# A change to a kernel

A Trainium2 kernel in Tile for eight cores. Each change is traced through the code before it is run; then its result is given, and at the end why.

## The inputs

From the reference program:

~~~python
D_MODEL = 1024
BATCH = 1
SEQ = 1024
DEPTH = 1
MEM_LEN = 256
RET_HEADS = 8
RET_DK = 64
RET_DV = 64
RET_CHUNK = 128
RET_WIDTH = RET_HEADS * RET_DV
RET_THETA_BASE = 10000.0
DIFF_HEADS = 4
DIFF_DQK = 64
DIFF_DV = 2 * DIFF_DQK
DIFF_WIDTH = DIFF_HEADS * DIFF_DV
Q_BLOCK = 128
MIX_WIDTH = RET_WIDTH + DIFF_WIDTH
RET_QK_COLS = RET_HEADS * RET_DK
DIFF_QK_COLS = DIFF_HEADS * 2 * DIFF_DQK
IN_SIZES = (RET_QK_COLS, RET_QK_COLS, RET_WIDTH, RET_WIDTH, DIFF_QK_COLS, DIFF_QK_COLS, DIFF_WIDTH)
IN_COLS = 2 * RET_QK_COLS + 2 * RET_WIDTH + 2 * DIFF_QK_COLS + DIFF_WIDTH
XATTN_HEADS = 4
XATTN_DH = D_MODEL // XATTN_HEADS
FFN_HIDDEN = -(-(8 * D_MODEL) // (3 * 256)) * 256
EPS = 1e-6
kernel_name = "hymba_retention_diffattn_memxattn_swiglu"
_drawn_inputs = setup_float32
def setup_float32(seed: int = 0) -> dict:
    key = jax.random.key(0)
    ks = jax.random.split(key, 24)
    f32 = jnp.float32
    def w(k, shape, fan_in):
        return jax.random.normal(k, shape, f32) * (fan_in ** -0.5)
    def gain(k, shape):
        return 1.0 + 0.02 * jax.random.normal(k, shape, f32)
    L = DEPTH
    return {
        "x": jax.random.normal(ks[0], (BATCH, SEQ, D_MODEL), f32),
        "mem": jax.random.normal(ks[1], (BATCH, MEM_LEN, D_MODEL), f32),
        "norm_mix": gain(ks[2], (L, D_MODEL)),
        "w_in": w(ks[3], (L, D_MODEL, IN_COLS), D_MODEL),
        "diff_q_gain": gain(ks[4], (L, DIFF_DQK)),
        "diff_k_gain": gain(ks[5], (L, DIFF_DQK)),
        "diff_lambda": 0.1 * jax.random.normal(ks[6], (L, 4, DIFF_DQK), f32),
        "diff_subln": gain(ks[7], (L, DIFF_DV)),
        "group_scale": gain(ks[8], (L, MIX_WIDTH)),
        "w_out": w(ks[9], (L, MIX_WIDTH, D_MODEL), MIX_WIDTH),
        "norm_x": gain(ks[10], (L, D_MODEL)),
        "norm_mem": gain(ks[11], (L, D_MODEL)),
        "xq": w(ks[12], (L, D_MODEL, D_MODEL), D_MODEL),
        "xkv": w(ks[13], (L, D_MODEL, 2 * D_MODEL), D_MODEL),
        "xq_gain": gain(ks[14], (L, XATTN_DH)),
        "xk_gain": gain(ks[15], (L, XATTN_DH)),
        "xo": w(ks[16], (L, D_MODEL, D_MODEL), D_MODEL),
        "norm_ffn": gain(ks[17], (L, D_MODEL)),
        "w_gate": w(ks[18], (L, D_MODEL, FFN_HIDDEN), D_MODEL),
        "w_up": w(ks[19], (L, D_MODEL, FFN_HIDDEN), D_MODEL),
        "w_down": w(ks[20], (L, FFN_HIDDEN, D_MODEL), FFN_HIDDEN),
    }
def setup_float32(seed=0):
    import zlib
    import numpy as np
    out = dict(_drawn_inputs(seed))
    spreads = {}
    factors = {'diff_q_gain': 6.183,
     'diff_k_gain': 5.316,
     'diff_subln': 5.216,
     'group_scale': 4.805,
     'norm_x': 8.0,
     'norm_mem': 8.0,
     'xq_gain': 8.0,
     'xk_gain': 8.0,
     'norm_ffn': 13.698}
    for name, (base, spread) in spreads.items():
        noise = np.random.default_rng([zlib.crc32(name.encode()), seed]).standard_normal(out[name].shape)
        drawn = base * np.exp(spread * noise) if base else spread * noise
        out[name] = __import__('jax').numpy.asarray(drawn.astype(out[name].dtype))
    for name, factor in factors.items():
        out[name] = (out[name] * factor).astype(out[name].dtype)
    return out
def setup_inputs():
    return {k: jnp.asarray(v).astype(jnp.bfloat16) for k, v in setup_float32(0).items()}
~~~

## The kernel

This version passes the check below. Parts that the changes do not touch are left out, as marked.

~~~python
import numpy as np
import ml_dtypes
import concourse.bass as bass
import concourse.tile as tile
from concourse import mybir
F32, F32R, F16, BF16 = mybir.dt.float32, mybir.dt.float32r, mybir.dt.float16, mybir.dt.bfloat16
ACTF = mybir.ActivationFunctionType
ALU = mybir.AluOpType
AX = mybir.AxisListType
EPS = 1e-6
ALL = ("core_a", "core_b", "hbm")
def input_shard_spec():
# ... lines 13 to 18 left out
def _tables():
# ... lines 20 to 26 left out
    tab = np.zeros((8, 64, 4, 1024), np.float64)
    for h in range(8):
        lg = np.log1p(-(2.0 ** (-5.0 - h)))
        gq = np.exp(lg * (pos - 512))
        gk = np.exp(-lg * (pos - 512)) * 64 ** -0.5
        tab[h, :, 0], tab[h, :, 1] = c * gq, c * gk
        tab[h, :, 2], tab[h, :, 3] = s * gq, s * gk
    return tab.astype(ml_dtypes.bfloat16)
def _consts():
    i = np.arange(128)
    ident = np.eye(128)
    blk = np.zeros((128, 128))
    for m in range(64):
        blk[(m + 32) % 64, m] = 1.0
    blk[64:, 64:] = 1.0 / 64
    bias = np.where(i[None, :] > i[:, None], -1e30, 0.0)
    m01 = (i[:, None] <= i[None, :]).astype(np.float64)
    return np.stack([ident, blk, bias, m01], 1).astype(ml_dtypes.bfloat16)
def kernel(tc, ins, outs):
    nc = tc.nc
    out = outs[0]
# ... lines 48 to 54 stand in the diff
    V, S, P, GP, SP = nc.vector, nc.scalar, nc.tensor, nc.gpsimd, nc.sync
    pid = SP.partition_id()
    from contextlib import ExitStack
    with ExitStack() as es:
        es.enter_context(tc.manual_schedule())
        pool = es.enter_context(tc.sbuf_pool(name="sb", bufs=1))
        wk = es.enter_context(tc.sbuf_pool(name="wk", bufs=2))
# ... lines 62 to 74 stand in the diff
            w = mm_tile()
            for _ in range(n):
                P.matmul(w[:], lhsT=id_b, rhs=cst[:].rearrange("p a b -> p (a b)"), start=True, stop=True)
        def gate(dst, src):
            GP.tensor_copy(out=dst, in_=src)
        x_own = T([128, 1024], BF16, "x_own")
        SP.dma_start(out=x_own[:], in_=ins["x"][0, :, :])
        gmr = E([8, 128], BF16, "gmr")
        S.dma_start(out=gmr[:], in_=ins["norm_mix"][0, :].rearrange("(a b) -> a b", b=128))
        cst = T([128, 4, 128], BF16, "cst")
# ... lines 85 to 98 stand in the diff
                 (192, 2560, 64, pid * 64), (256, 1024, 64, pid * 64),
                 (320, 3072, 128, (pid // 2) * 128), (448, 1536, 64, pid * 64)]
        def load_win(sel):
# ... lines 102 to 107 stand in the diff
        diff_r = T([128, 8, 128], F16, "diff_r")
        h2T = hT
        a_r1 = T([128, 8, 256], BF16, "a_r1")
        a_r2 = T([128, 8, 96], BF16, "a_r2")
        OC = [(0, 256), (256, 256), (512, 256), (768, 256)]
        ybuf = hT[:].rearrange("p a b c -> p (a b c)").bitcast(BF16)
        y_all = [ybuf[:, 8 * c0:8 * c0 + 8 * n].rearrange("p (r n) -> p r n", n=n) for c0, n in OC]
        shared = [hT, kv_all, ret_r, diff_r, a_r1, a_r2]
        cc = es.enter_context(tc.collective(replica_groups=G, shared_outs=[t[:] for t in shared], sems=20))
        sem_i = iter(cc.sems)
        def bcast(dst, src, **kw):
# ... lines 119 to 126 stand in the diff
            S.activation(out=r[:], in_=ss, func=ACTF.Ln, bias=epsb[:], scale=1.0 / n)
            S.activation(out=r[:], in_=r[:], func=ACTF.Exp, scale=-0.5)
            return r
# ... lines 130 to 140 stand in the diff
        V.scalar_tensor_tensor(out=jx, in0=x_own[:, 512:1024], scalar=1.0, in1=x_own[:, 512:1024], op0=ALU.mult, op1=ALU.mult,
                               accum_out=ssx[:, 1:2])
        sx = T([128, 1], F32, "sx")
        V.tensor_tensor(out=sx[:], in0=ssx[:, 0:1], in1=ssx[:, 1:2], op=ALU.add)
        rx = rstd_of(sx[:], 1024, "rx")
# ... lines 146 to 151 stand in the diff
            for k in range(4):
                P.transpose(tp[:, k, :], xn[:, 512 * hh + 128 * k:512 * hh + 128 * k + 128], id_h[:])
            for k in range(4):
                kk = 4 * hh + k
                if hh == 0:
                    V.tensor_scalar(out=hT_own[:, kk, :], in0=tp[:, k, :], scalar1=gmix[:, kk:kk + 1], scalar2=None, op0=ALU.mult)
                else:
                    S.activation(out=hT_own[:, kk, :], in_=tp[:, k, :], func=ACTF.Copy, scale=gmix[:, kk:kk + 1])
        for k0, k1 in ((0, 2), (4, 6), (2, 4), (6, 8)):
            bcast(hT[:, k0:k1, :, :], hT_own[:, k0:k1, :], repeat="R p k f -> S p k R f")
# ... lines 162 to 178 stand in the diff
        wgu1 = T([128, 8, 2, 256], BF16, "wgu1")
        wgu2 = T([128, 8, 2, 96], BF16, "wgu2")
        def load_w(t, name, j):
            SP.dma_start(out=t[:, 2 * j:2 * j + 2, :], in_=ins[name][0, 256 * j:256 * j + 256, :].rearrange("(k p) c -> p k c", p=128))
        for j in range(4):
            load_w(w_out, "w_out", j)
        for j in range(4):
            load_w(xq, "xq", j)
        id_r = T([128, 128], F32R, "id_r")
# ... lines 188 to 212 stand in the diff
            U = E([128, 512], F32R, "U", bufs=2)
            dr = E([128, 512], F32, "dr", bufs=2)
# ... lines 215 to 253 stand in the diff
        P.transpose(g_ps[:], gr[:, :], cst[0:64, 0, 0:64])
        gains = T([128, 64], F32, "gains")
        V.tensor_copy(out=gains[:], in_=g_ps[:])
        gnx, gnm, gnf, ggrp = (gains[:, 8 * i:8 * i + 8] for i in range(4))
# ... lines 258 to 278 stand in the diff
            if sp is None:
                sp = s_tile()
            for c in range(0, n, 512):
                w = min(512, n - c)
                last = c + w == n
                P.matmul(sp[:, c:c + w], lhsT=QD[:, 128 * i:128 * i + 128], rhs=KT[:, c:c + w], start=True, stop=not last)
                if last:
                    P.matmul(sp[:, n - 128:n], lhsT=id_b, rhs=bias_b, start=False, stop=True)
            nm = E([128, 1], F32, "nm", bufs=3)
            V.tensor_reduce(out=nm[:], in_=sp[:, 0:n], axis=AX.X, op=ALU.max, negate=True)
            pr = E([128, 1024], F16, "pr", bufs=3)
            l = E([128, 1], F32, "l", bufs=4)
            S.activation(out=pr[:, 0:n], in_=sp[:, 0:n], func=ACTF.Exp, bias=nm[:], accum_out=l[:])
            dst_[i] = [pr, l]
        def db(i):
            pr, l = dst_[i]
            pp_ = mm_tile((128, 8, 128), F16)
            for j in range(i + 1):
                P.transpose(pp_[:, j, :], pr[:, 128 * j:128 * j + 128], id_h[:])
# ... lines 298 to 304 stand in the diff
            ops = mm_tile((128, 128))
            for j in range(i + 1):
                P.matmul(ops[:], lhsT=pt[:, j, :], rhs=vsb[:, j, 64:192], start=(j == 0), stop=(j == i))
            S.activation(out=diff_s[:, i, :], in_=ops[:], func=ACTF.Copy, scale=rl[:])
# ... lines 309 to 327 stand in the diff
                for m in range(n + 1):
                    P.matmul(rp[:, n, :], lhsT=krow[:, m, :], rhs=vsb[:, m, 0:64], start=(m == 0), stop=(m == n))
            S.activation(out=rs[0:64, :, :], in_=rp[0:64, :, :], func=ACTF.Copy)
        def ret_o():
            op_ = mm_tile((128, 8, 64))
            for n in range(8):
                P.matmul(op_[:, n, :], lhsT=stm[:, n, :], rhs=vsb[:, n, 0:64], start=True, stop=(n == 0))
                if n > 0:
                    P.matmul(op_[:, n, :], lhsT=QR[:, 128 * n:128 * n + 128], rhs=rs[:, n - 1, :], start=False, stop=True)
            sq = rgc
            S.activation(out=sq[:], in_=op_[:], func=ACTF.Square)
            o1 = E([128, 8, 64], F32, "o1")
            V.tensor_tensor(out=o1[:], in0=op_[:], in1=sg[:], op=ALU.mult)
            R["o"], R["sq"] = o1, sq
        def ret_fin():
            so = E([128, 8], F32, "so")
            V.tensor_reduce(out=so[:], in_=R["sq"][:], axis=AX.X, op=ALU.add)
            ro = rstd_of(so[:], 64, "ro", 8)
            R["ro"] = ro
        def ret_send():
            V.tensor_tensor(out=ret_s[:], in0=R["o"][:], in1=R["ro"][:].unsqueeze(2).to_broadcast([128, 8, 64]), op=ALU.mult)
            bcast(ret_r[:], ret_s[:], rearrange="R p S f -> S p R f")
        def sigmoid_gate():
            e = rgc
            S.activation(out=e[:], in_=rgc[:], func=ACTF.Exp, scale=-1.0)
            S.activation(out=e[:], in_=e[:], func=ACTF.Ln, bias=1.0)
            S.activation(out=e[:], in_=e[:], func=ACTF.Exp, scale=-1.0)
            GP.tensor_tensor(out=sg[:], in0=e[:], in1=vsb[:, :, 192:256], op=ALU.mult)
# ... lines 356 to 364 left out
        def memory_kv():
# ... lines 366 to 372 left out
            kvp = mm_tile()
            for b in range(2):
                for k in range(8):
                    P.matmul(kvp[:, 256 * b:256 * b + 256], lhsT=mT[:, k, 128 * b:128 * b + 128], rhs=xg[:, k, :], start=(k == 0), stop=(k == 7))
            R["kvp"] = kvp
        def memory_kv2():
            rm, kvp = R["rm"], R["kvp"]
            kvr = L([128, 2, 256], F32, "kvr")
            for b in range(2):
                S.activation(out=kvr[:, b, :], in_=kvp[:, 256 * b:256 * b + 256], func=ACTF.Copy, scale=rm[:, b:b + 1])
            ssk = T([128, 2], F32, "ssk")
            for b in range(2):
                S.activation(out=junk[:, 0:256], in_=kvr[:, b, :], func=ACTF.Square, accum_out=ssk[:, b:b + 1])
            rk_ = rstd_of(ssk[:], 256, "rk_", 2)
            kn = L([128, 2, 256], F16, "kn")
            for b in range(2):
# ... lines 389 to 394 stand in the diff
                    P.transpose(ktp[:, dh, 128 * b:128 * b + 128], kn[:, b, 128 * dh:128 * dh + 128], id_h[:])
            kv_own = T([128, 512], F16, "kv_own")
            V.scalar_tensor_tensor(out=kv_own[:], in0=ktp[:].rearrange("p a b -> p (a b)"), scalar=flag[:, 0:1], in1=vraw[:],
                                   op0=ALU.mult, op1=ALU.add)
# ... lines 399 to 466 stand in the diff
            P.transpose(mp[:, k, :], ret_r[:, 2 * k:2 * k + 2, :].rearrange("p a b -> p (a b)"), id_h[:])
        for k in range(4):
            V.tensor_scalar(out=mixT[:, k, :], in0=mp[:, k, :], scalar1=ggrp[:, k:k + 1], scalar2=None, op0=ALU.mult)
        memory_kv()
        gate(wgu1[0:1, 0, 0, 0:1], diff_r[0:1, 0, 0:1])
        for i, k in enumerate(("w_gate", "w_up")):
            src = ins[k][0, :, :].rearrange("(k p) c -> p k c", p=128)
            SP.dma_start(out=wgu1[:, :, i, :], in_=src[:, :, 0:256])
            SP.dma_start(out=wgu2[:, :, i, :], in_=src[:, :, 256:352])
        early.__exit__(None, None, None)
# ... lines 477 to 495 stand in the diff
            else:
                V.scalar_tensor_tensor(out=jd[:, 1, :], in0=dd[:, h, :], scalar=1.0, in1=dd[:, h, :], op0=ALU.mult, op1=ALU.mult,
                                       accum_out=sd[:, h:h + 1])
        rd = rstd_of(sd[:], 128, "rd", 4)
        for h in range(4):
            V.tensor_scalar(out=dn[:, h, :], in0=dd[:, h, :], scalar1=rd[:, h:h + 1], scalar2=None, op0=ALU.mult)
        mps = [mm_tile((128, 2, 128), F16) for _ in range(2)]
        for h in range(4):
            P.transpose(mps[h // 2][:, h % 2, :], dn[:, h, :], id_h[:])
        for h in range(2):
# ... lines 506 to 539 stand in the diff
            gate(wd1[0:1, 2 * r, 0:1], on)
# ... lines 541 to 552 stand in the diff
            qn = L([128, 256], F16, "qn", bufs=2)
            V.tensor_scalar(out=qn[:], in0=qp[:], scalar1=rq[:], scalar2=None, op0=ALU.mult)
            X["q", h] = qn
        def xT(h):
            qtp = mm_tile((128, 2, 128), F16)
            for d in range(2):
                P.transpose(qtp[:, d, :], X["q", h][:, 128 * d:128 * d + 128], id_h[:])
            qT = L([128, 2, 128], F16, "qT", bufs=2)
            for d in range(2):
                V.tensor_scalar(out=qT[:, d, :], in0=qtp[:, d, :], scalar1=gqk[:, d:d + 1], scalar2=None, op0=ALU.mult)
            X["qT", h] = qT
        def xS(h):
            sp = mm_tile((128, 256))
            for d in range(2):
                P.matmul(sp[:], lhsT=X["qT", h][:, d, :], rhs=kv_all[:, h, 256 * d:256 * d + 256], start=(d == 0), stop=(d == 1))
            nm = L([128, 1], F32, "xnm", bufs=2)
            V.tensor_reduce(out=nm[:], in_=sp[:], axis=AX.X, op=ALU.max, negate=True)
# ... lines 570 to 572 left out
            X["p", h] = pr, l
        def xU(h):
            pr, l = X["p", h]
            rl = L([128, 1], F32, "xrl", bufs=2)
            V.reciprocal(rl[:], l[:])
            pn = L([128, 256], F16, "xpn", bufs=2)
            V.tensor_scalar(out=pn[:], in0=pr[:], scalar1=rl[:], scalar2=None, op0=ALU.mult)
            ptp = mm_tile((128, 2, 128), F16)
            for d in range(2):
                P.transpose(ptp[:, d, :], pn[:, 128 * d:128 * d + 128], id_h[:])
            pT = L([128, 2, 128], F16, "xpT", bufs=2)
            V.tensor_copy(out=pT[:], in_=ptp[:])
            X["pT", h] = pT
        def xV(h):
            otp = mm_tile((128, 2, 128))
            for dv in range(2):
                for kb in range(2):
# ... lines 590 to 627 stand in the diff
        S.preload_act_table(ACTF.Silu)
        for k0, k1 in ((0, 2), (4, 6), (2, 4), (6, 8)):
            bcast(h2T[:, k0:k1, :, :], h2own[:, k0:k1, :], repeat="R p k f -> S p k R f")
        warm(10)
        a1 = L([128, 8, 256], BF16, "a1")
        a2 = L([128, 8, 96], BF16, "a2")
        aT = L([128, 22, 128], BF16, "aT")
        def glu(gp, at, b, n):
            sl = T([128, 256], F32, "sl", p=wk)
            S.activation(out=sl[:, 0:n], in_=gp[:, 0:n], func=ACTF.Silu)
            V.tensor_tensor(out=at[:, b, :], in0=gp[:, n:2 * n], in1=sl[:, 0:n], op=ALU.mult)
        def a_transpose(c0, src, n):
            tpa = mm_tile((128, 8, 128), BF16)
            flat = src[:].rearrange("p a b -> p (a b)")
            for c in range(n):
                o = 128 * (c0 % 16 + c)
                P.transpose(tpa[:, c, :], flat[:, o:o + 128], id_b)
            V.tensor_copy(out=aT[:, c0:c0 + n, :], in_=tpa[:, 0:n, :])
        gps = [mm_tile() for _ in range(4)]
        for ki, k in enumerate(KORD):
            for b in range(4):
                P.matmul(gps[b][:], lhsT=h2T[:, k, b, :], rhs=wgu1[:, k, :, :].rearrange("p a b -> p (a b)"), start=(ki == 0), stop=(ki == 7))
        for b in range(4):
            glu(gps[b][:], a1, b, 256)
        for r in range(6, 8):
            load_wd1(r, a1[0:1, 0, 0:1])
        for r in range(8):
            q0, row, left = 96 * r, 352 * r + 256, 96
            while left:
                c, p0 = q0 // 128, q0 % 128
                n = min(left, 128 - p0)
# ... lines 659 to 665 stand in the diff
        bcast(a_r1[:], a1[:], rearrange="R p S f -> S p R f")
        for b in range(8):
            gp = mm_tile()
            for k in range(8):
                P.matmul(gp[:, 0:192], lhsT=h2T[:, k, b, :], rhs=wgu2[:, k, :, :].rearrange("p a b -> p (a b)"), start=(k == 0), stop=(k == 7))
            glu(gp[:], a2, b, 96)
            if b in (5, 7):
                a_transpose(4 * b - 20, a_r1, 8)
        bcast(a_r2[:], a2[:], rearrange="R p S f -> S p R f")
        ob = out[0, :, :].rearrange("(r p) c -> p r c", p=128)
        for i, (c0, n) in enumerate(OC):
            dp = mm_tile((128, n))
            for k in range(22):
# ... lines 679 to 681 left out
                P.matmul(dp[:], lhsT=aT[:, k, :], rhs=w, start=(k == 0), stop=(k == 21))
# ... lines 683 to 686 left out
~~~

## The check

Each version is built for the chip and then run in the instruction-level simulator with its race detector on. The run must end, and the outputs must be finite and agree with the reference within bounds. A version can fail by a data race, a semaphore race, a deadlock, NaN or inf, wrong values, a read of memory that it has not written, or a refusal by the build. The simulator fills memory that was never written with NaN and refuses most reads of bytes that still belong to an earlier tile. Tile gives a tile its slot at its first write; tiles of one tag take their slots in the order in which the code first writes them, while other ready work may be reordered; a deadlock over slots is found when the kernel is built. The race detector takes semaphore waits and drains, with what follows from them, as order. Queue order serves between TensorE's matmuls and transposes, except in the row-tile case below; on another engine it does not order a compute instruction's write after an earlier compute instruction's read, whatever the distance. It also counts as data races, when nothing orders them, two engines on one PSUM bank and 32-partition quadrant, reads included; two matmuls from different row tiles of one tiling mode into one bank and quadrant; and two Pool instructions in which different Q7 cores both read or both write the same 16 partitions, the cores being counted from each operand's start partition. A wait on an engine's compute instruction covers its earlier compute instructions. Most reads of SBUF or PSUM bytes last written under another tensor's name are refused, padding included.

## Change 1, to the kernel above

~~~diff
--- before.py
+++ after.py
@@ -48,7 +48,9 @@
     G = [list(range(8))]
     t_tab = nc.inline_tensor(_tables(), name="tab_rot")
     t_const = nc.inline_tensor(_consts(), name="tab_const")
-    fl = np.zeros((8, 128, 2), np.float32)
+    fl = np.zeros((8, 128, 4), np.float32)
+    fl[0::2, :, 2] = 1.0
+    fl[1::2, :, 3] = 1.0
     fl[:4, :, 0] = 1.0
     fl[4:, :, 1] = 1.0
     t_flag = nc.inline_tensor(fl, name="tab_flag")
@@ -62,13 +64,15 @@
         early = tc.sbuf_pool(name="early", bufs=1)
         ep = early.__enter__()
         epsum = tc.psum_pool(name="pse", bufs=1)
-        PS = {"p": epsum.__enter__(), "mm": 2, "S": 3}
+        PS = {"p": epsum.__enter__(), "mm": 8, "S": 0}
         def T(shape, dt, name, p=pool, **kw):
             return p.tile(shape, dt, name=name, **kw)
         def E(shape, dt, name, **kw):
             return ep.tile(shape, dt, name=name, **kw)
         def mm_tile(shape=(128, 512), dt=F32):
             return PS["p"].tile(list(shape), dt, name="mm", tag="mm", bufs=PS["mm"])
+        def y_tile():
+            return PS["p"].tile([128, 512], F32, name="yps", tag="y", bufs=2)
         def s_tile(shape=(128, 1024)):
             return PS["p"].tile(list(shape), F32, name="Sps", tag="S", bufs=PS["S"])
         def warm(n):
@@ -85,14 +89,9 @@
         S.dma_start(out=cst[:], in_=t_const[:, :, :])
         S.preload_act_table_set("natural_log_exp_and_others")
         gr = E([64, 128], BF16, "gr")
+        epsb = T([128, 1], F32, "epsb")
+        GP.memset(epsb[:], EPS)
         GP.memset(gr[:], 1.0)
-        GP.dma_start(out=gr[45:46, 64:128], in_=ins["diff_q_gain"][0:1, :])
-        GP.dma_start(out=gr[46:47, 64:128], in_=ins["diff_k_gain"][0:1, :])
-        for i, k in enumerate(["norm_x", "norm_mem", "norm_ffn", "group_scale"]):
-            GP.dma_start(out=gr[8 * i:8 * i + 8, :], in_=ins[k][0, :].rearrange("(a b) -> a b", b=128))
-        GP.dma_start(out=gr[40:41, :], in_=ins["diff_subln"][0:1, :])
-        GP.dma_start(out=gr[41:43, :], in_=ins["xq_gain"][0, :].rearrange("(a b) -> a b", b=128))
-        GP.dma_start(out=gr[43:45, :], in_=ins["xk_gain"][0, :].rearrange("(a b) -> a b", b=128))
         win = E([128, 8, 512], BF16, "win")
         wsrc = ins["w_in"][0, :, :].rearrange("(k p) c -> p k c", p=128)
         wcols = [(0, 0, 64, pid * 64), (64, 2048, 64, pid * 64), (128, 512, 64, pid * 64),
@@ -102,6 +101,13 @@
             for dst, src, n, off in sel:
                 SP.dma_start(out=win[:, :, dst:dst + n], in_=wsrc[:, :, bass.ds(off + src, n)])
         load_win(wcols[:4])
+        SP.dma_start(out=gr[45:46, 64:128], in_=ins["diff_q_gain"][0:1, :])
+        SP.dma_start(out=gr[46:47, 64:128], in_=ins["diff_k_gain"][0:1, :])
+        for i, k in enumerate(["norm_x", "norm_mem", "norm_ffn", "group_scale"]):
+            SP.dma_start(out=gr[8 * i:8 * i + 8, :], in_=ins[k][0, :].rearrange("(a b) -> a b", b=128))
+        SP.dma_start(out=gr[40:41, :], in_=ins["diff_subln"][0:1, :])
+        SP.dma_start(out=gr[41:43, :], in_=ins["xq_gain"][0, :].rearrange("(a b) -> a b", b=128))
+        SP.dma_start(out=gr[43:45, :], in_=ins["xk_gain"][0, :].rearrange("(a b) -> a b", b=128))
         hT = T([128, 8, 8, 128], F16, "hT")
         kv_all = T([128, 8, 512], F16, "kv_all")
         ret_r = T([128, 8, 64], F16, "ret_r")
@@ -119,8 +125,6 @@
             sem = next(sem_i)
             inc = cc.remote_dma_broadcast_einops(dst, src, remote_sem=sem, **kw)
             cc.wait_inc(sem, inc, acquire=[dst])
-        epsb = T([128, 1], F32, "epsb")
-        GP.memset(epsb[:], EPS)
         junk = T([128, 1024], BF16, "junk")
         def rstd_of(ss, n, name, cols=1):
             r = T([128, cols], F32, name, p=wk)
@@ -130,11 +134,6 @@
         id_b, bias_b, m01 = cst[:, 0, :], cst[:, 2, :], cst[:, 3, :]
         id_h = T([128, 128], F16, "id_h")
         V.tensor_copy(out=id_h[:], in_=id_b)
-        warm(6)
-        gm_ps = mm_tile((128, 8), BF16)
-        P.transpose(gm_ps[:], gmr[:], cst[0:8, 0, 0:8])
-        gmix = T([128, 8], F32, "gmix")
-        V.tensor_copy(out=gmix[:], in_=gm_ps[:])
         ssx = T([128, 2], F32, "ssx")
         jx = junk[:, 512:1024]
         S.activation(out=junk[:, 0:512], in_=x_own[:, 0:512], func=ACTF.Square, accum_out=ssx[:, 0:1])
@@ -146,6 +145,11 @@
         xn = E([128, 1024], F16, "xn")
         for hh in range(2):
             V.tensor_scalar(out=xn[:, 512 * hh:512 * hh + 512], in0=x_own[:, 512 * hh:512 * hh + 512], scalar1=rx[:], scalar2=None, op0=ALU.mult)
+        gm_ps = mm_tile((128, 8), BF16)
+        P.transpose(gm_ps[:], gmr[:], cst[0:8, 0, 0:8])
+        warm(3)
+        gmix = T([128, 8], F32, "gmix")
+        V.tensor_copy(out=gmix[:], in_=gm_ps[:])
         hT_own = T([128, 8, 128], F16, "hT_own")
         for hh in range(2):
             tp = mm_tile((128, 4, 128), F16)
@@ -162,17 +166,17 @@
         KORD = (0, 1, 4, 5, 2, 3, 6, 7)
         gate(win[0:1, 0, 256:257], hT_own[0:1, 7, 0:1])
         load_win(wcols[4:])
+        flag = T([128, 4], F32, "flag")
+        SP.dma_start(out=flag[:], in_=t_flag[bass.ds(pid, 1), :, :].rearrange("o p f -> (o p) f"))
+        lamt = T([128, 4, 64], BF16, "lamt")
+        SP.dma_start(out=lamt[:].rearrange("p a b -> p (a b)"),
+                     in_=ins["diff_lambda"][0:1, :, :].rearrange("o a b -> o (a b)").to_broadcast([128, 256]))
         tab = E([64, 4, 1024], BF16, "tab")
         SP.dma_start(out=tab[:], in_=t_tab[bass.ds(pid, 1), :, :, :].rearrange("o p a f -> (o p) a f"))
         mem = E([128, 2, 1024], BF16, "mem")
         SP.dma_start(out=mem[:], in_=ins["mem"][0, :, :].rearrange("(b p) d -> p b d", p=128))
         xkv = E([128, 8, 256], BF16, "xkv")
         SP.dma_start(out=xkv[:], in_=ins["xkv"][0, :, :].rearrange("(k p) c -> p k c", p=128))
-        flag = T([128, 2], F32, "flag")
-        SP.dma_start(out=flag[:], in_=t_flag[bass.ds(pid, 1), :, :].rearrange("o p f -> (o p) f"))
-        lamt = T([128, 4, 64], BF16, "lamt")
-        SP.dma_start(out=lamt[:].rearrange("p a b -> p (a b)"),
-                     in_=ins["diff_lambda"][0:1, :, :].rearrange("o a b -> o (a b)").to_broadcast([128, 256]))
         w_out = T([128, 8, 1024], BF16, "w_out")
         xq = T([128, 8, 1024], BF16, "xq")
         xo = T([128, 8, 1024], BF16, "xo")
@@ -188,25 +192,37 @@
         V.tensor_copy(out=id_r[:], in_=id_b)
         blk_r = E([128, 128], F32R, "blk_r")
         V.tensor_copy(out=blk_r[:], in_=cst[:, 1, :])
-        QR = E([128, 1024], F32R, "QR")
+        QR = E([128, 1024], BF16, "QR")
+        KR = E([128, 1024], BF16, "KR")
         QD = E([128, 1024], F32R, "QD")
         KT = E([128, 1024], F32R, "KT")
-        GP.memset(QR[64:128, :].bitcast(F32), 0.0)
+        GP.memset(QR[64:128, :], 0.0)
+        GP.memset(KR[64:128, :], 0.0)
+        GP.memset(KT[0:64, :].bitcast(F32), 0.0)
         GP.memset(QD[0:64, :].bitcast(F32), 0.0)
         krow = E([128, 8, 128], BF16, "krow")
         GP.memset(krow[:, :, 64:128], 0.0)
-        rs = E([128, 7, 64], F32R, "rs")
-        GP.memset(rs[64:128, :, :].bitcast(F32), 0.0)
+        rs = E([128, 7, 64], BF16, "rs")
+        GP.memset(rs[64:128, :, :], 0.0)
         vsb = E([128, 8, 256], F16, "vsb")
         ret_s = T([128, 8, 64], F16, "ret_s")
         diff_s = T([128, 8, 128], F16, "diff_s")
-        warm(7)
-        qk_ = [s_tile() for t in range(2)]
-        qk = [[qk_[t][:, 512 * hf:512 * hf + 512] for hf in range(2)] for t in range(2)]
+        warm(5)
+        qk = [[mm_tile() for hf in range(2)] for t in range(2)]
         for ki, k in enumerate(KORD):
             for t in range(2):
                 for hf in range(2):
-                    P.matmul(qk[t][hf], lhsT=win[:, k, 128 * t:128 * t + 128], rhs=hT[:, k, 4 * hf:4 * hf + 4, :], start=(ki == 0), stop=(ki == 7))
+                    P.matmul(qk[t][hf][:], lhsT=win[:, k, 128 * t:128 * t + 128], rhs=hT[:, k, 4 * hf:4 * hf + 4, :], start=(ki == 0), stop=(ki == 7))
+        msc = T([128, 1], F32, "msc")
+        def lambda_const():
+            lp = T([128, 2, 64], F32, "lp")
+            ls = T([128, 2], F32, "ls")
+            V.tensor_tensor(out=lp[:], in0=lamt[:, 0:4:2, :], in1=lamt[:, 1:4:2, :], op=ALU.mult)
+            V.tensor_reduce(out=ls[:], in_=lp[:], axis=AX.X, op=ALU.add)
+            S.activation(out=ls[:], in_=ls[:], func=ACTF.Exp)
+            V.tensor_tensor(out=msc[:], in0=ls[:, 1:2], in1=ls[:, 0:1], op=ALU.subtract)
+            V.tensor_scalar(out=msc[:], in0=msc[:], scalar1=-0.2, scalar2=flag[:, 3:4], op0=ALU.add, op1=ALU.mult)
+            V.tensor_tensor(out=msc[:], in0=msc[:], in1=flag[:, 2:3], op=ALU.add)
         Us, Ds, p2s = {}, {}, {}
         def u_evac(t, hf):
             tp_ = qk[t][hf]
@@ -215,39 +231,40 @@
             S.activation(out=U[0:64, :], in_=tp_[0:64, :], func=ACTF.Copy)
             S.activation(out=U[64:128, :], in_=tp_[64:128, :], func=ACTF.Square)
             V.tensor_copy(out=dr[64:128, :], in_=tp_[64:128, :])
-            cs = slice(512 * hf, 512 * hf + 512)
-            dst = QR if t == 0 else KT
-            GP.tensor_tensor(out=dst[0:64, cs], in0=U[0:64, :].bitcast(F32), in1=tab[:, t, cs], op=ALU.mult)
-            Us[t, hf], Ds[t, hf] = U, dr
+            t1 = E([64, 512], F32, "t1", bufs=2)
+            GP.tensor_tensor(out=t1[:], in0=U[0:64, :].bitcast(F32), in1=tab[:, t, 512 * hf:512 * hf + 512], op=ALU.mult)
+            Us[t, hf], Ds[t, hf] = (U, t1), dr
         def u_blk(t, hf):
             p2s[t, hf] = mm_tile()
-            P.matmul(p2s[t, hf][:], lhsT=blk_r[:], rhs=Us[t, hf][:], start=True, stop=True)
+            P.matmul(p2s[t, hf][:], lhsT=blk_r[:], rhs=Us[t, hf][0][:], start=True, stop=True)
         def u_fin(t, hf):
             cs = slice(512 * hf, 512 * hf + 512)
             p2 = p2s[t, hf]
-            U, dr = Us[t, hf], Ds[t, hf]
+            (U, t1), dr = Us[t, hf], Ds[t, hf]
             lnt = E([128, 512], F32, "lnt", bufs=2)
             S.activation(out=lnt[64:128, :], in_=p2[64:128, :], func=ACTF.Ln, bias=epsb[64:128, :])
             S.activation(out=lnt[64:128, :], in_=lnt[64:128, :], func=ACTF.Exp, scale=-0.5)
             u = E([64, 512], F32, "u", bufs=2)
             V.tensor_tensor(out=u[:], in0=p2[0:64, :], in1=tab[:, 2 + t, cs], op=ALU.mult)
-            dst = QR if t == 0 else KT
-            GP.tensor_tensor(out=dst[0:64, cs], in0=dst[0:64, cs].bitcast(F32), in1=u[:], op=ALU.add)
+            dst = QR if t == 0 else KR
+            GP.tensor_tensor(out=dst[0:64, cs], in0=t1[:], in1=u[:], op=ALU.add)
             dst = QD if t == 0 else KT
             gn = gqd if t == 0 else gains[:, 46:47]
             V.scalar_tensor_tensor(out=dst[64:128, cs], in0=dr[64:128, :], scalar=gn[64:128, 0:1], in1=lnt[64:128, :],
                                    op0=ALU.mult, op1=ALU.mult)
-        def v_mm(b2, vp):
-            for b in range(2):
-                for k in range(8):
-                    P.matmul(vp[:, b, :], lhsT=hT[:, k, 2 * b2 + b, :], rhs=win[:, k, 256:512], start=(k == 0), stop=(k == 7))
-        def v_evac(b2, vp, eng):
+        vps = {}
+        def v_mm(b):
+            if b % 2 == 0:
+                vps[b // 2] = mm_tile((128, 2, 256))
+            vp = vps[b // 2]
+            for k in range(8):
+                P.matmul(vp[:, b % 2, :], lhsT=hT[:, k, b, :], rhs=win[:, k, 256:512], start=(k == 0), stop=(k == 7))
+        def v_evac(b2, eng):
             if eng == "S":
-                S.activation(out=vsb[:, 2 * b2:2 * b2 + 2, :], in_=vp, func=ACTF.Copy)
+                S.activation(out=vsb[:, 2 * b2:2 * b2 + 2, :], in_=vps[b2][:], func=ACTF.Copy)
             else:
-                V.tensor_copy(out=vsb[:, 2 * b2:2 * b2 + 2, :], in_=vp)
-        vs = s_tile((128, 2, 2, 256))
-        v_mm(0, vs[:, 0])
+                V.tensor_copy(out=vsb[:, 2 * b2:2 * b2 + 2, :], in_=vps[b2][:])
+        v_mm(0)
         u_evac(0, 0)
         u_evac(1, 0)
         g_ps = mm_tile((128, 64), BF16)
@@ -258,21 +275,29 @@
         gqd = T([128, 1], F32, "gqd")
         V.tensor_scalar(out=gqd[:], in0=gains[:, 45:46], scalar1=0.125, scalar2=None, op0=ALU.mult)
         u_blk(0, 0)
+        v_mm(1)
         u_fin(0, 0)
-        v_mm(1, vs[:, 1])
         u_blk(1, 0)
-        v_evac(0, vs[:, 0], "V")
+        lambda_const()
+        v_mm(2)
+        u_fin(1, 0)
         u_evac(0, 1)
-        u_fin(1, 0)
-        v_evac(1, vs[:, 1], "V")
         u_evac(1, 1)
-        vs2 = s_tile((128, 2, 2, 256))
-        v_mm(2, vs2[:, 0])
+        v_evac(0, "V")
+        v_mm(3)
         u_blk(0, 1)
+        v_mm(4)
         u_fin(0, 1)
-        v_mm(3, vs2[:, 1])
         u_blk(1, 1)
-        v_evac(2, vs2[:, 0], "S")
+        v_mm(5)
+        u_fin(1, 1)
+        v_evac(1, "V")
+        v_mm(6)
+        v_mm(7)
+        epsum.__exit__(None, None, None)
+        epsum = tc.psum_pool(name="psd", bufs=1, reuse_waits="tile")
+        PS["p"] = epsum.__enter__()
+        PS["mm"], PS["S"] = 4, 2
         dst_ = {}
         def da(i, sp=None):
             n = 128 * (i + 1)
@@ -298,7 +323,7 @@
             pt = E([128, 8, 128], F16, "pt", bufs=2)
             V.tensor_copy(out=pt[:, 0:i + 1, :], in_=pp_[:, 0:i + 1, :])
             rl = E([128, 1], F32, "rl", bufs=3)
-            V.reciprocal(rl[:], l[:])
+            V.tensor_tensor(out=rl[:], in0=msc[:], in1=l[:], op=ALU.divide)
             dst_[i] = [pt, rl]
         def dc(i):
             pt, rl = dst_[i]
@@ -309,19 +334,17 @@
         stm = E([128, 8, 128], F16, "stm")
         R = {}
         def ret_k():
-            kp = mm_tile((128, 8, 64))
+            kp = mm_tile((128, 8, 128), BF16)
             for n in range(8):
-                P.matmul(kp[:, n, :], lhsT=KT[:, 128 * n:128 * n + 128], rhs=id_r[:, 0:64], start=True, stop=True)
-            S.activation(out=krow[:, :, 0:64], in_=kp[:], func=ACTF.Copy)
-        def ret_s_():
-            sps = s_tile()
-            for hf in range(2):
-                sp = sps[:, 512 * hf:512 * hf + 512]
-                for i in range(4):
-                    n = 4 * hf + i
-                    P.matmul(sp[:, 128 * i:128 * i + 128], lhsT=KT[:, 128 * n:128 * n + 128], rhs=QR[:, 128 * n:128 * n + 128], start=True, stop=True)
-                V.tensor_tensor(out=stm[:, 4 * hf:4 * hf + 4, :], in0=sp.rearrange("p (a b) -> p a b", a=4),
-                                in1=m01.unsqueeze(1).to_broadcast([128, 4, 128]), op=ALU.mult)
+                P.transpose(kp[:, n, :], KR[:, 128 * n:128 * n + 128], id_b)
+            S.activation(out=krow[:, :, 0:64], in_=kp[:, :, 0:64], func=ACTF.Copy)
+        def ret_s_(hf):
+            sp = mm_tile()
+            for i in range(4):
+                n = 4 * hf + i
+                P.matmul(sp[:, 128 * i:128 * i + 128], lhsT=KR[:, 128 * n:128 * n + 128], rhs=QR[:, 128 * n:128 * n + 128], start=True, stop=True)
+            V.tensor_tensor(out=stm[:, 4 * hf:4 * hf + 4, :], in0=sp[:].rearrange("p (a b) -> p a b", a=4),
+                            in1=m01.unsqueeze(1).to_broadcast([128, 4, 128]), op=ALU.mult)
         def ret_r_():
             rp = mm_tile((128, 7, 64))
             for n in range(7):
@@ -389,6 +412,9 @@
                 V.tensor_scalar(out=kn[:, b, :], in0=kvr[:, b, :], scalar1=rk_[:, b:b + 1], scalar2=None, op0=ALU.mult)
             vraw = L([128, 512], F16, "vraw")
             GP.tensor_scalar(out=vraw[:], in0=kvr[:].rearrange("p a b -> p (a b)"), scalar1=flag[:, 1:2], scalar2=None, op0=ALU.mult)
+            R["kn"], R["vraw"] = kn, vraw
+        def memory_send():
+            kn, vraw = R["kn"], R["vraw"]
             ktp = mm_tile((128, 2, 256), F16)
             for b in range(2):
                 for dh in range(2):
@@ -399,68 +425,59 @@
             bcast(kv_all[:], kv_own[:], repeat="R p f -> S p R f")
         gqk = T([128, 2], F32, "gqk")
         gdiff = T([128, 4], F32, "gdiff")
-        neglam = T([128, 1], F32, "neglam")
         def small_consts():
             GP.tensor_scalar(out=gqk[:], in0=gains[:, 41:43], scalar1=1.0 / 16, scalar2=None, op0=ALU.mult)
             GP.tensor_tensor(out=gqk[:], in0=gqk[:], in1=gains[:, 43:45], op=ALU.mult)
             GP.tensor_scalar(out=gdiff[:], in0=ggrp[:, 4:8], scalar1=gains[:, 40:41], scalar2=None, op0=ALU.mult)
             GP.tensor_scalar(out=gdiff[:], in0=gdiff[:], scalar1=0.8, scalar2=None, op0=ALU.mult)
-            lp = T([128, 2, 64], F32, "lp")
-            ls = T([128, 2], F32, "ls")
-            V.tensor_tensor(out=lp[:], in0=lamt[:, 0:4:2, :], in1=lamt[:, 1:4:2, :], op=ALU.mult)
-            V.tensor_reduce(out=ls[:], in_=lp[:], axis=AX.X, op=ALU.add)
-            S.activation(out=ls[:], in_=ls[:], func=ACTF.Exp)
-            V.tensor_tensor(out=neglam[:], in0=ls[:, 1:2], in1=ls[:, 0:1], op=ALU.subtract)
-            V.tensor_scalar(out=neglam[:], in0=neglam[:], scalar1=0.2, scalar2=None, op0=ALU.subtract)
-        sp01 = s_tile()
-        da(0, sp01[:, 0:512])
-        da(1, sp01[:, 512:1024])
-        u_fin(1, 1)
-        v_evac(3, vs2[:, 1], "S")
+        da(0, mm_tile())
+        v_evac(2, "S")
+        v_evac(3, "S")
+        da(1, mm_tile())
         rgc = E([128, 8, 64], F32, "rgc")
         GP.tensor_scalar(out=rgc[:], in0=vsb[:, :, 192:256], scalar1=-80.0, scalar2=None, op0=ALU.max)
         sg = E([128, 8, 64], F32, "sg")
+        da(7)
         db(0)
-        sp23 = s_tile()
-        da(2, sp23[:, 0:512])
-        da(3, sp23[:, 512:1024])
+        da(6)
+        db(1)
         dc(0)
-        sigmoid_gate()
-        db(1)
         ret_k()
         dc(1)
-        ret_s_()
+        db(7)
+        ret_s_(0)
+        dc(7)
+        da(5)
+        db(6)
+        ret_s_(1)
+        dc(6)
+        ret_r_()
+        da(4)
+        db(5)
+        sigmoid_gate()
+        dc(5)
+        for j in range(4):
+            gate(xo[0:1, 2 * j, 0:1], diff_s[0:1, 7, 0:1])
+            load_w(xo, "xo", j)
+        da(2, mm_tile())
+        ret_o()
+        db(4)
+        da(3, mm_tile())
+        dc(4)
+        ret_fin()
         db(2)
-        da(7)
-        dc(2)
+        ret_send()
         db(3)
-        ret_r_()
         memory_xg(0)
         memory_xg(1)
-        da(6)
+        small_consts()
+        dc(2)
         dc(3)
-        ret_o()
-        db(7)
-        da(5)
-        ret_fin()
-        dc(7)
-        db(6)
-        ret_send()
-        da(4)
-        for j in range(4):
-            gate(xo[0:1, 2 * j, 0:1], diff_s[0:1, 2, 0:1])
-            load_w(xo, "xo", j)
-        small_consts()
-        dc(6)
-        db(5)
-        dc(5)
+        bcast(diff_r[:], diff_s[:], rearrange="R p S f -> S p R f")
         memory_stats()
-        db(4)
-        dc(4)
-        bcast(diff_r[:], diff_s[:], rearrange="R p S f -> S p R f")
         epsum.__exit__(None, None, None)
         PS["p"] = es.enter_context(tc.psum_pool(name="psl", bufs=1, reuse_waits="tile"))
-        PS["mm"], PS["S"] = 4, 2
+        PS["mm"], PS["S"] = 6, 0
         mixT = T([128, 8, 128], F16, "mixT")
         mp = mm_tile((128, 4, 128), F16)
         for k in range(4):
@@ -477,19 +494,19 @@
         lp_ = es.enter_context(tc.sbuf_pool(name="late", bufs=1, reuse_waits="tile"))
         def L(shape, dt, name, **kw):
             return lp_.tile(shape, dt, name=name, **kw)
-        yp = s_tile()
+        yp = [y_tile(), y_tile()]
         for c in range(2):
-            P.matmul(yp[:, 512 * c:512 * c + 512], lhsT=id_b, rhs=x_own[:, 512 * c:512 * c + 512], start=True, stop=False)
+            P.matmul(yp[c][:], lhsT=id_b, rhs=x_own[:, 512 * c:512 * c + 512], start=True, stop=False)
         def w_out_half(k0):
             for c in range(2):
                 for k in range(k0, k0 + 4):
-                    P.matmul(yp[:, 512 * c:512 * c + 512], lhsT=mixT[:, k, :], rhs=w_out[:, k, 512 * c:512 * c + 512], start=False, stop=(k == 7))
+                    P.matmul(yp[c][:], lhsT=mixT[:, k, :], rhs=w_out[:, k, 512 * c:512 * c + 512], start=False, stop=(k == 7))
         w_out_half(0)
-        dd = L([128, 4, 128], F32, "dd")
+        dd = L([128, 4, 128], F16, "dd")
         sd = T([128, 4], F32, "sd")
         dn = L([128, 4, 128], F16, "dn")
         jd = L([128, 2, 128], BF16, "jd")
-        V.scalar_tensor_tensor(out=dd[:], in0=diff_r[:, 1:8:2, :], scalar=neglam[:], in1=diff_r[:, 0:8:2, :], op0=ALU.mult, op1=ALU.add)
+        V.tensor_tensor(out=dd[:], in0=diff_r[:, 1:8:2, :], in1=diff_r[:, 0:8:2, :], op=ALU.add)
         for h in range(4):
             if h % 2 == 0:
                 S.activation(out=jd[:, 0, :], in_=dd[:, h, :], func=ACTF.Square, accum_out=sd[:, h:h + 1])
@@ -506,34 +523,34 @@
             V.tensor_scalar(out=mixT[:, 4 + h, :], in0=mps[0][:, h, :], scalar1=gdiff[:, h:h + 1], scalar2=None, op0=ALU.mult)
             S.activation(out=mixT[:, 6 + h, :], in_=mps[1][:, h, :], func=ACTF.Copy, scale=gdiff[:, 2 + h:3 + h])
         w_out_half(4)
+        memory_kv2()
         def add_norm_T(yp, dst_res, gn, dstT, tag):
             ss2 = T([128, 2], F32, "ss2" + tag)
-            V.tensor_copy(out=dst_res[:, 0:512], in_=yp[:, 0:512])
-            S.activation(out=junk[:, 0:512], in_=yp[:, 0:512], func=ACTF.Square, accum_out=ss2[:, 0:1])
+            V.tensor_copy(out=dst_res[:, 0:512], in_=yp[0][:])
+            S.activation(out=junk[:, 0:512], in_=yp[0][:], func=ACTF.Square, accum_out=ss2[:, 0:1])
             s1 = T([128, 1], F32, "s1" + tag)
             GP.tensor_scalar(out=s1[:], in0=ss2[:, 0:1], scalar1=1.0 / 1024, scalar2=EPS, op0=ALU.mult, op1=ALU.add)
-            S.activation(out=junk[:, 512:1024], in_=yp[:, 512:1024], func=ACTF.Square, accum_out=ss2[:, 1:2])
-            V.tensor_copy(out=dst_res[:, 512:1024], in_=yp[:, 512:1024])
+            S.activation(out=junk[:, 512:1024], in_=yp[1][:], func=ACTF.Square, accum_out=ss2[:, 1:2])
+            V.tensor_copy(out=dst_res[:, 512:1024], in_=yp[1][:])
             r = T([128, 1], F32, "r" + tag, p=wk)
             S.activation(out=r[:], in_=ss2[:, 1:2], func=ACTF.Ln, bias=s1[:], scale=1.0 / 1024)
             S.activation(out=r[:], in_=r[:], func=ACTF.Exp, scale=-0.5)
             warm(5)
             dg = T([128, 128], F32R, "dg" + tag)
             V.tensor_scalar(out=dg[:], in0=id_b, scalar1=r[:], scalar2=None, op0=ALU.mult)
+            tqs = []
             for c in range(2):
                 tq = mm_tile()
                 for k in range(4):
                     P.matmul(tq[:, 128 * k:128 * k + 128], lhsT=dst_res[:, 512 * c + 128 * k:512 * c + 128 * k + 128], rhs=dg[:], start=True, stop=True)
-                for k in range(4):
-                    kk = 4 * c + k
-                    if c == 0:
-                        V.tensor_scalar(out=dstT[:, kk, :], in0=tq[:, 128 * k:128 * k + 128], scalar1=gn[:, kk:kk + 1], scalar2=None, op0=ALU.mult)
-                    else:
-                        S.activation(out=dstT[:, kk, :], in_=tq[:, 128 * k:128 * k + 128], func=ACTF.Copy, scale=gn[:, kk:kk + 1])
+                tqs.append(tq)
+            for k in range(4):
+                V.tensor_scalar(out=dstT[:, k, :], in0=tqs[0][:, 128 * k:128 * k + 128], scalar1=gn[:, k:k + 1], scalar2=None, op0=ALU.mult)
+                S.activation(out=dstT[:, 4 + k, :], in_=tqs[1][:, 128 * k:128 * k + 128], func=ACTF.Copy, scale=gn[:, 4 + k:5 + k])
         x1 = L([128, 1024], F32R, "x1")
         x1T = L([128, 8, 128], F16, "x1T")
         add_norm_T(yp, x1, gnx, x1T, "a")
-        memory_kv2()
+        memory_send()
         wd1 = L([128, 16, 1024], BF16, "wd1")
         wd2 = L([128, 6, 1024], BF16, "wd2")
         def load_wd1(r, on):
@@ -541,12 +558,15 @@
             SP.dma_start(out=wd1[:, 2 * r:2 * r + 2, :],
                          in_=ins["w_down"][0, 352 * r:352 * r + 256, :].rearrange("(c p) n -> p c n", p=128))
         oT = L([128, 8, 128], F16, "oT")
-        x2p = s_tile()
+        x2p = [y_tile(), y_tile()]
         X = {}
         def xP(h):
             qp = mm_tile((128, 256))
             for ki, k in enumerate(KORD):
                 P.matmul(qp[:], lhsT=x1T[:, k, :], rhs=xq[:, k, 256 * h:256 * h + 256], start=(ki == 0), stop=(ki == 7))
+            X["qp", h] = qp
+        def xQ(h):
+            qp = X["qp", h]
             sqq = L([128, 1], F32, f"sqq{h}")
             S.activation(out=junk[:, 0:256], in_=qp[:], func=ACTF.Square, accum_out=sqq[:])
             rq = rstd_of(sqq[:], 256, "rq")
@@ -590,38 +610,41 @@
                     P.matmul(otp[:, dv, :], lhsT=kv_all[:, 4 + h, 256 * kb + 128 * dv:256 * kb + 128 * dv + 128], rhs=X["pT", h][:, kb, :],
                              start=(kb == 0), stop=(kb == 1))
             S.activation(out=oT[:, 2 * h:2 * h + 2, :], in_=otp[:], func=ACTF.Copy)
-        def xX(h):
+        def xX(k0, k1):
             for c in range(2):
-                for k in (2 * h, 2 * h + 1):
-                    P.matmul(x2p[:, 512 * c:512 * c + 512], lhsT=oT[:, k, :], rhs=xo[:, k, 512 * c:512 * c + 512], start=False, stop=(k == 7))
+                for k in range(k0, k1):
+                    P.matmul(x2p[c][:], lhsT=oT[:, k, :], rhs=xo[:, k, 512 * c:512 * c + 512], start=False, stop=(k == 7))
         xP(0)
+        xQ(0)
         for r in range(6):
             load_wd1(r, x1T[0:1, 7, 0:1])
         xP(1)
+        xQ(1)
         for c in range(2):
-            P.matmul(x2p[:, 512 * c:512 * c + 512], lhsT=id_r[:], rhs=x1[:, 512 * c:512 * c + 512], start=True, stop=False)
+            P.matmul(x2p[c][:], lhsT=id_r[:], rhs=x1[:, 512 * c:512 * c + 512], start=True, stop=False)
         xT(0)
         xP(2)
         xS(0)
         xT(1)
+        xQ(2)
         xP(3)
+        xU(0)
         xS(1)
-        xU(0)
+        xQ(3)
+        xV(0)
         xT(2)
-        xV(0)
+        xX(0, 2)
         xS(2)
         xU(1)
         xT(3)
         xV(1)
-        xX(0)
         xS(3)
+        xX(2, 4)
         xU(2)
+        xU(3)
         xV(2)
-        xX(1)
-        xU(3)
         xV(3)
-        xX(2)
-        xX(3)
+        xX(4, 8)
         x2 = L([128, 1024], F32R, "x2")
         h2own = L([128, 8, 128], F16, "h2own")
         add_norm_T(x2p, x2, gnf, h2own, "b")
@@ -659,7 +682,7 @@
                 SP.dma_start(out=wd2[p0:p0 + n, c, :], in_=ins["w_down"][0, row:row + n, :])
                 q0, row, left = q0 + n, row + n, left - n
         for b in range(4, 8):
-            gp = s_tile((128, 512))
+            gp = mm_tile()
             for k in range(8):
                 P.matmul(gp[:], lhsT=h2T[:, k, b, :], rhs=wgu1[:, k, :, :].rearrange("p a b -> p (a b)"), start=(k == 0), stop=(k == 7))
             glu(gp[:], a1, b, 256)
~~~

### Trace

1. Diff hunks in order.
- `fl` widens to 4 columns: parity flags in columns 2 and 3.
- `pse`: `mm` 8 bufs, `S` 0. New `y_tile` tag `y`, 2 bufs.
- `epsb` moves up. The `gr` DMAs move from GP to SP.
- `gm_ps`, `gmix` and warm move behind `xn`.
- `flag` and `lamt` load earlier. `flag` is [128,4].
- `QR`, `rs` become BF16. New `KR` BF16. `KT[0:64]` is zeroed.
- qk uses four `mm` tiles. `lambda_const` builds `msc`. `t1` is new. `v_mm` goes per block.
- `pse` closes before `da`; `psd` opens with `mm` 4 and `S` 2, `reuse_waits="tile"`.
- `rl` becomes `msc / l`. `ret_k` transposes `KR`. `ret_s_` goes by halves.
- `memory_kv2` splits into itself and `memory_send`. `neglam` goes.
- Orders of `da/db/dc` and of `xP..xX` change. `psl`: `mm` 6 plus `y` 2.
- `dd` is F16 and a plain add. `gp` of blocks 4-7 is an `mm_tile`.

2. Flags. `fl[0::2, :, 2] = 1.0` and `fl[1::2, :, 3] = 1.0`. On an even core `msc` = (ls1 - ls0 - 0.2)*0 + 1 = 1. On an odd core it is ls1 - ls0 - 0.2, the old `neglam`. The sender scales its map by this through `rl`, so `dd` = odd slots + even slots matches the old `scalar=neglam` form. F16 adds rounding to `dd`, which already came from F16 inputs. Old columns 0 and 1 are unchanged. `flag` and `lamt` are DMAed, in program text, before `lambda_const` reads them.

3. `gr`. `GP.memset(gr[:], 1.0)` precedes the SP DMAs in program text, and Tile orders the write after write. Rows 0-31, 40, 41-42, 43-44 and 45-46 are filled before `g_ps` reads `gr`. `epsb` is set before `rstd_of` or `u_fin` reads it.

4. `pse` slots. Does the ring of 8 block? Counted as a ring, in order of first write: gm_ps 0, warm 1, tp 2 and 3, warm 4, qk(0,0) 5, qk(0,1) 6, qk(1,0) 7, qk(1,1) 0, vps0 1, g_ps 2, p2(0,0) 3, p2(1,0) 4, vps1 5, p2(0,1) 6, vps2 7, p2(1,1) 0, vps3 1. By this count vps1 needs `u_evac(0, 0)`, written earlier. p2(0,1) needs `u_evac(0, 1)`, earlier. vps2 needs `u_evac(1, 0)`; p2(1,1) needs `u_evac(1, 1)`; vps3 needs `v_evac(0, "V")`. All stand before the claimant, so no cycle.

5. `v_mm` pairs: block 0 writes half 0 and finishes at k=7; block 1 then sends `start=True` into the same bank. The Trainium skill's PSUM page says the flag clears written-bits over the bank, not data, so finished half 0 survives.

6. Rotations. `t1`, `U`, `dr` have 2 bufs. The third use is `u_evac(0, 1)`, after `u_fin(0, 0)`; the fourth is `u_evac(1, 1)`, after `u_fin(1, 0)`. `gqd` exists before `u_fin(0, 0)`.

7. Pool closing. vps2 and vps3 are read by `v_evac(2, "S")` and `v_evac(3, "S")` after `epsum.__exit__`. Does `psd` overwrite them or wait in a cycle? If `psd` lays `mm` on banks 0-3 and `S` on 4-7, and `pse` fills as the ring of step 4 counts, then `da(0)` takes bank 0, last p2(1,1), whose reads in `u_fin(1, 1)` came earlier. vps2 would then sit in bank 7 and vps3 in bank 1. `da(1)` takes bank 1 after `v_evac(3)`. `da(7)` takes banks 4-5 and `da(6)` 6-7, after `v_evac(2)`. Neither clobber nor cycle follows from this layout, and the call order suits it exactly. Whether the builder admits a read of a tile after its pool has closed is not printed; that stays open.

8. `psd` `mm`, counted as a ring of 4: da0 0, da1 1, pp0 2, pp1 3, ops0 0, kp 1, ops1 2, pp7 3, sps0 0, ops7 1, pp6 2, sps1 3, ops6 0, rp 1, pp5 2, ops5 3, da2 0, op_ 1, pp4 2, da3 3, ops4 0, pp2 1, pp3 2, ops2 3, ops3 0. Each slot's former reader is earlier: pp2 follows both readers of `op_` in `ret_o`, ops4 follows da2's `Exp`.

9. SBUF rotations. `pr` (3): order 0,1,7,6,5,4,2,3. da6 needs db0, da5 db1, da4 db7, da2 db6, da3 db5; all earlier. `l` (4): da5 needs db0, da4 db1, da2 db7, da3 db6. `pt` (2): db7 needs dc0, db6 dc1, db5 dc7, db4 dc6, db2 dc5, db3 dc4. All stand earlier in the text.

10. Operands. `P.transpose(kp[:, n, :], KR...)` has BF16 in and out, 8x128x2 = 2048 bytes, one bank. `KR[64:128]` is zeroed, and only `kp[:, :, 0:64]` is read. `KT[0:64]` is now zero and `QD[0:64]` was, so the score contracts over rows 64-127. `QR` with `KR` and `rs` pairs BF16 with BF16. GP reads `U`, `tab`, `t1`, `u`: all SBUF. `rl` divides two SBUF [128,1] F32 tiles; `ALU.divide` is a new op here, and the Vector page describes hardware divide ops in the pipe. The BF16 rounding of `QR` and `KR` is about 2^-9 relative; `krow` was already BF16, and gq up to about e^16 fits its range.

11. `gate(xo..., diff_s[0:1, 7, 0:1])` follows `dc(7)`, which writes it. `sg` is written by `sigmoid_gate` before `ret_o`. `rgc` is reused as `sq` only after that.

12. `psl`: 6 + 2 = 8 banks; `memory_kv2` reads kvp before `memory_send` writes ktp. `x2p` takes the `y` slots at its first matmul, after `add_norm_T` read both `yp` tiles. Its group starts with `id_r` and stops at k=7 in `xX(4, 8)`.

13. Cross attention, counted as a ring from a=qp0: qp1 b, qtp0 c, qp2 d, sp0 e, qtp1 f, qp3 a, ptp0 b, sp1 c, otp0 d (after `xQ(2)`), qtp2 e, sp2 f, ptp1 a (after `xQ(3)`). `qn2` follows `xT(0)`, `qn3` follows `xT(1)`; `xpT` has at most two live. At most two `X["p"]` are live; their bufs are in lines left out.

14. SBUF growth: `t1` 4096 + `KR` 2048 - `QR` 2048 - `rs` 896 = 3200 bytes in `early`. The total cannot be formed, as `memory_xg` is left out.

15. Broadcast order remains hT, ret, diff, kv, h2. h2 into hT needs every core's diff send, whose `dc` reads `vsb`, hence all `v_mm` reads of hT are done.

16. No failure was found. The riskiest access is the read of vps2 and vps3 beyond `epsum.__exit__`; `reuse_waits="tile"` with `v_evac(3, "S")` ahead of `da(1, mm_tile())` closes it under the layout of step 7. A refusal or deadlock there, then space, are the residual risks. Forecast: it passes.

Verdict before the run: it passes the check (chance of passing: 76 in 100).

### Result

The version deadlocked.

~~~text
concourse.bass_interp.DeadlockException: Deadlock detected!
Core 0, ins I-430, BassTilePoolBoundary (release boundary of pool pse) from kernel.py::297 deadlocked waiting for instruction I-446, InstActivation from kernel.py::264 to complete in instruction I-430
Core 0, ins I-430, BassTilePoolBoundary (release boundary of pool pse) from kernel.py::297 deadlocked waiting for instruction I-447, InstActivation from kernel.py::264 to complete in instruction I-430
Core 0, ins I-430, BassTilePoolBoundary (release boundary of pool pse) from kernel.py::297 deadlocked waiting for instruction I-1628, BassTileRelease from test.py::544 to start in instruction I-430
Core 0, ins I-430, BassTilePoolBoundary (release boundary of pool pse) from kernel.py::297 deadlocked waiting for instruction I-1622, BassTileRelease from test.py::544 to start in instruction I-430
Core 0, ins I-431, BassTilePoolBoundary (alloc boundary of pool psd) from kernel.py::299 deadlocked waiting for instruction I-430, BassTilePoolBoundary (release boundary of pool pse) from kernel.py::297 to start in instruction I-431
Core 0, ins I-439, InstMatmult from kernel.py::309 deadlocked waiting for instruction I-431, BassTilePoolBoundary (alloc boundary of pool psd) from kernel.py::299 to complete in instruction I-439
Core 0, ins I-440, InstMatmult from kernel.py::311 deadlocked waiting for instruction I-431, BassTilePoolBoundary (alloc boundary of pool psd) from kernel.py::299 to complete in instruction I-440
Core 0, ins I-440, InstMatmult from kernel.py::311 deadlocked waiting for instruction I-439, InstMatmult from kernel.py::309 to start in instruction I-440
Core 0, ins I-442, InstTensorReduce from kernel.py::313 de
~~~

## Trying a fix

The message has I-430, the release boundary of `pse` (line 297), waiting for the activations I-446 and I-447 (line 264, the copies of `v_evac(2, "S")` and `v_evac(3, "S")`) and for two tile releases. I-431, the alloc boundary of `psd`, waits for I-430; the matmuls I-439 and I-440 of `da(0)` wait for I-431. The rest is cut, but in the code the scalar `Exp` of `da(0)` needs those matmuls and stands before both copies in the scalar queue, under `manual_schedule`. That closes the cycle. The change set it off by closing `pse` while `vps[2]` and `vps[3]` were unread. `reuse_waits="tile"` did not lift the boundary. Putting both copies after `v_mm(7)` gives every `pse` tile its last reader before the exit and keeps the new pools. The `psd` exit shows no printed late reader.

~~~diff
--- before.py
+++ after.py
@@ -295,4 +295,6 @@
         v_mm(6)
         v_mm(7)
+        v_evac(2, "S")
+        v_evac(3, "S")
         epsum.__exit__(None, None, None)
         epsum = tc.psum_pool(name="psd", bufs=1, reuse_waits="tile")
@@ -432,6 +434,4 @@
             GP.tensor_scalar(out=gdiff[:], in0=gdiff[:], scalar1=0.8, scalar2=None, op0=ALU.mult)
         da(0, mm_tile())
-        v_evac(2, "S")
-        v_evac(3, "S")
         da(1, mm_tile())
         rgc = E([128, 8, 64], F32, "rgc")
~~~

Both copies then wait only for `v_mm(5)` and `v_mm(7)`, which stand before the boundary, so the release and the opening of `psd` can proceed in program order. No tile, bank or byte is added, and `vsb` is complete before `rgc` and `dc(0)` read it. A second fault may have been hidden: a race, or the 3200 bytes more in `early` against lines left out. The printed rings show none, so passing is likely. Chance of passing: 82 in 100.

The patched version stopped with an error in the simulator.

~~~text
concourse.bass_interp.WorkerFailure: Worker process crashed during simulation: 1 (exit code 1), 2 (exit code 1), 3 (exit code 1), 4 (exit code 1), 5 (exit code 1), 6 (exit code 1), 7 (exit code 1), 8 (exit code 1)
Worker 1 raised NotImplementedError: DVE TensorTensor out=[dt.float32@rl_472_set:[[1, 128], [1, 1]]] in=[dt.float32@msc_281_set:[[1, 128], [1, 1]], dt.float32@l_446_set:[[1, 128], [1, 1]]] op=AluOpType.divide  update:S[DVE_88]++1 layer=timed_kernel: divide has no VectorE implementation on trn2 (neuron-cc rejects it); use GpSimd
(The other workers' errors are in this exception's `raised`, and on stderr.)
~~~

### A second try, on top of the first

The run shows the first fault is gone: no deadlock is named, and the simulation got as far as a fault that it hid. Worker 1 refuses a VectorE `TensorTensor` with output `rl`, inputs `msc` and `l`, and `AluOpType.divide`: divide has no VectorE implementation on trn2. The printed errors are of worker 1; the other seven crashed too, with their texts on stderr. The line is the change's own `V.tensor_tensor(out=rl[:], in0=msc[:], in1=l[:], op=ALU.divide)` in `db`, the one printed divide. The repair here supplies `msc / l` from operations that VectorE runs. `V.reciprocal(rl[:], l[:])`, as the kernel had before, followed by a product with `msc` gives it and keeps the signed weight of odd cores in `diff_s`.

~~~diff
--- before.py
+++ after.py
@@ -326,5 +326,6 @@
             V.tensor_copy(out=pt[:, 0:i + 1, :], in_=pp_[:, 0:i + 1, :])
             rl = E([128, 1], F32, "rl", bufs=3)
-            V.tensor_tensor(out=rl[:], in0=msc[:], in1=l[:], op=ALU.divide)
+            V.reciprocal(rl[:], l[:])
+            V.tensor_tensor(out=rl[:], in0=rl[:], in1=msc[:], op=ALU.mult)
             dst_[i] = [pt, rl]
         def dc(i):
~~~

Both operations already stand elsewhere in the kernel on VectorE with F32 operands in SBUF, and Tile orders the product after the reciprocal. The extra rounding is far below that of the F16 maps, and no tile is added. What remains is the stretch after the first `db`, which no run has reached: a race there, or the BF16 rounding of `QR`, `KR` and `rs` against the bounds. The trace found neither, so passing is likely. Chance of passing: 84 in 100.

The patched version passed the check.

The run confirms that the patched version passes the check; it was not run on a chip. The patch cures both faults and keeps the new pools and the signed scaling of the maps. It gives up having `da(0)` ahead of the two copies on ScalarE. "Both copies then wait only for `v_mm(5)` and `v_mm(7)`" is false: in ScalarE's queue they also stand behind the `Ln` and `Exp` of `u_fin(1, 1)`.

## Why change 1 failed

The first message gives the deciding rule: a pool's release boundary waits for the readers of its tiles, even those written after the close. Before the change `pse` closed only after `dc(4)`, when every printed reader of its tiles had been written.

The second rule comes from the second run: VectorE has no divide in a `tensor_tensor` on trn2. Before the change `rl` was a plain `V.reciprocal`.

On a chip. The build stops while the instructions are being ordered, so no program exists and nothing reaches a chip.

The trace in hindsight. Step 7 reached the right place and closed it wrongly. It reasoned by bank: "Neither clobber nor cycle follows from this layout". That assumed that `da(0)` needs only bank 0. The boundary waits for the readers of vps2 and vps3 too. Step 16 relied on `reuse_waits="tile"` under that layout, though it kept a deadlock there as a residual risk.

A walk along ScalarE would have shown the danger: after the close come the `Exp` of `da(0)`, then the two `v_evac` copies, so any whole-pool wait at the close meets itself. The printed code offered a contrast: in the passing kernel `v_evac(3, vs2[:, 1], "S")` also follows `da(1, ...)`, but no pool closes between its matmuls and that copy.

The order of first writes in step 4 recounts correctly. Step 10 took `ALU.divide` in a `tensor_tensor` as supported by the Vector page, which describes the divide operations for `Reciprocal`. The second run refused that line, and the patched version replaces it by a reciprocal and a product.

To carry over. When a change closes a PSUM pool earlier and opens another, list every reader of the old pool's tiles, and for each one written after the close check whether it stands behind, or waits for, work of the new pool. A reader left behind new-pool work on its in-order engine can deadlock with the pool boundary, even with `reuse_waits="tile"` on the new pool. An ALU operation that is new to an engine needs its own evidence for that very instruction.
